# A change to a kernel

A Trainium2 kernel in raw Bass for eight cores. Each change is traced through the code before it is run; then its result is given, and at the end why.

## The inputs

From the reference program:

~~~python
D_MODEL = 1024
BATCH = 8
SEQ = 4096
DEPTH = 1
CHUNK = 64
MEM_LEN = 256
GLA_HEADS = 4
GLA_DK = D_MODEL // 2
GLA_DV = D_MODEL
GLA_HDK = GLA_DK // GLA_HEADS
GLA_HDV = GLA_DV // GLA_HEADS
GLA_GATE_RANK = 16
GLA_GATE_TEMP = 16.0
POOL_WINDOWS = (2, 4, 8, 16)
POOL_GROUPS = len(POOL_WINDOWS)
POOL_WIDTH = D_MODEL // 2
POOL_GROUP_DIM = POOL_WIDTH // POOL_GROUPS
XA_HEADS = 4
XA_HEAD_DIM = 128
XA_WIDTH = XA_HEADS * XA_HEAD_DIM
N_BRANCH = 3
D_FF = 2816
EPS = 1e-6
IN_SPLITS = (GLA_DK, GLA_DK, GLA_DV, GLA_DV, GLA_GATE_RANK, POOL_WIDTH, XA_WIDTH, N_BRANCH * D_MODEL)
IN_WIDTH = sum(IN_SPLITS)
def setup_inputs(seed: int = 0) -> dict:
    key = jax.random.key(seed)
    ks = jax.random.split(key, 32)
    L = DEPTH
    def dense(k, shape, fan_in):
        return jax.random.normal(k, shape, jnp.float32) * (fan_in ** -0.5)
    def gain(k, n):
        return 1.0 + 0.02 * jax.random.normal(k, (L, n), jnp.float32)
    return {
        "x": jax.random.normal(ks[0], (BATCH, SEQ, D_MODEL), jnp.float32),
        "mem": jax.random.normal(ks[1], (BATCH, MEM_LEN, D_MODEL), jnp.float32),
        "ffn1_pre_g": gain(ks[2], D_MODEL),
        "ffn1_w_in": dense(ks[3], (L, D_MODEL, 2 * D_FF), D_MODEL),
        "ffn1_w_out": dense(ks[4], (L, D_FF, D_MODEL), D_FF),
        "ffn1_post_g": gain(ks[5], D_MODEL),
        "mix_pre_g": gain(ks[6], D_MODEL),
        "w_in": dense(ks[7], (L, D_MODEL, IN_WIDTH), D_MODEL),
        "w_fu": dense(ks[8], (L, GLA_GATE_RANK, GLA_DK), GLA_GATE_RANK),
        "b_f": 0.1 * jax.random.normal(ks[9], (L, GLA_DK), jnp.float32),
        "gla_norm_g": gain(ks[10], GLA_DV),
        "w_pool": dense(ks[11], (L, POOL_GROUPS, POOL_GROUP_DIM, POOL_GROUP_DIM), POOL_GROUP_DIM),
        "pool_scale": gain(ks[12], POOL_WIDTH),
        "mem_norm_g": gain(ks[13], D_MODEL),
        "w_mem_kv": dense(ks[14], (L, D_MODEL, 2 * XA_WIDTH), D_MODEL),
        "w_up_gla": dense(ks[15], (L, GLA_DV, D_MODEL), GLA_DV),
        "w_up_pool": dense(ks[16], (L, POOL_WIDTH, D_MODEL), POOL_WIDTH),
        "w_up_xattn": dense(ks[17], (L, XA_WIDTH, D_MODEL), XA_WIDTH),
        "w_o": dense(ks[18], (L, D_MODEL, D_MODEL), D_MODEL),
        "mix_post_g": gain(ks[19], D_MODEL),
        "ffn2_pre_g": gain(ks[20], D_MODEL),
        "ffn2_w_in": dense(ks[21], (L, D_MODEL, 2 * D_FF), D_MODEL),
        "ffn2_w_out": dense(ks[22], (L, D_FF, D_MODEL), D_FF),
        "ffn2_post_g": gain(ks[23], D_MODEL),
        "final_g": gain(ks[24], D_MODEL),
    }
~~~

## The kernel

This version passes the check below. Parts that the changes do not touch are left out, as marked.

~~~python
import numpy as np
from contextlib import ExitStack
import concourse.bass as bass
import concourse.mybir as mybir
from concourse.bass_utils import run_bass_kernel_spmd
F32 = mybir.dt.float32
BF16 = mybir.dt.bfloat16
AF = mybir.ActivationFunctionType
ALU = mybir.AluOpType
AX = mybir.AxisListType
D = 1024
S_LEN = 4096
T = 1024
U = 512
NT = S_LEN // T
NB = U // 128
DFF = 2816
FC = DFF // 128
MEM = 256
INW = 7184
EPS = 1e-6
NSLOT = 5
# ... lines 23 to 25 left out
NX = 12
# ... lines 27 to 33 left out
    def tick(self, *name):
        self.n += 1
        if name:
            self[name if len(name) > 1 else name[0]] = self.n
        return 1
# ... lines 39 to 74 left out
def emit(nc, P, A, V, ntiles):
    def din(name, shape):
        return nc.dram_tensor(name, shape, F32, kind="ExternalInput").ap()
    x = din("x", [S_LEN, D])
    mem = din("mem", [MEM, D])
    W = {
        "w1_in": din("ffn1_w_in", [D, 2 * DFF]), "w1_out": din("ffn1_w_out", [DFF, D]),
        "w2_in": din("ffn2_w_in", [D, 2 * DFF]), "w2_out": din("ffn2_w_out", [DFF, D]),
# ... lines 83 to 89 stand in the diff
    W["up_pool"] = din("w_up_pool", [512, D])
    W["up_xattn"] = din("w_up_xattn", [512, D])
    W["w_o"] = din("w_o", [D, D])
    gains = {n: din(n, [D]) for n in ("ffn1_pre_g", "ffn1_post_g", "mix_pre_g", "mix_post_g",
                                      "ffn2_pre_g", "ffn2_post_g", "final_g", "mem_norm_g")}
    gng_d = din("gng", [128, 8])
# ... lines 96 to 101 stand in the diff
        def sb(name, shape, dt):
            return es.enter_context(nc.sbuf_tensor(name, shape, dt))
        def sem(name):
            return es.enter_context(nc.semaphore(name))
        xres = sb("xres", [128, NX, D], F32)
# ... lines 107 to 116 stand in the diff
        ssx = sb("ssx", [128, 3, NB], F32)
        rsp = sb("rsp", [128, NB], F32)
# ... lines 119 to 122 left out
        mask = sb("mask", [128, U], BF16)
        gng = sb("gng_t", [128, 8], F32)
# ... lines 125 to 136 stand in the diff
        den = sb("den", [128, 2, 4], F32)
        rden = sb("rden", [128, 2, 4], F32)
        uT2 = sb("uT", [128, FC * T], BF16)
        uT = uT2[:].rearrange("p (j t) -> p j t", j=FC)
        lo = [0]
        def part(n):
            a = uT2[:, lo[0]:lo[0] + n]
            lo[0] += n
            return a
        oreg = part(8192)
# ... lines 147 to 153 stand in the diff
        qT = part(2048).rearrange("p (h t) -> p h t", h=4)
        kreg = part(4096)
        kt = kreg[:, 0:2048].rearrange("p (b d) -> p b d", b=4)
# ... lines 157 to 171 left out
        osq = hbuf[:].rearrange("p b (j t) -> p b j t", j=8)
# ... lines 173 to 175 left out
        psb = [es.enter_context(nc.psum_tensor(f"ps{i}", [128, 512], F32)) for i in range(8)]
        def psum16(i):
            return psb[i][:].bitcast(BF16)
        pe_done = sem("pe_done")
        act_done = sem("act_done")
        dve_done = sem("dve_done")
        const_in = sem("const_in")
        ident_in = sem("ident_in")
        wpool_in = sem("wpool_in")
# ... lines 185 to 193 left out
        def kept_at(slab):
            if slab[0] == "up_xattn" or slab[0] == "w_in" and slab[3] >= 4112 + 2048:
# ... lines 196 to 201 stand in the diff
        for i, slab in enumerate(plan):
            if slab[0] != "kv":
# ... lines 204 to 209 stand in the diff
            return gain_in[n % NG], 16 * (n // NG + 1)
# ... lines 211 to 218 left out
        def xslot(u, b):
            return (u * NB + b) % NX
# ... lines 221 to 234 left out
        def out_bank(stage, n, b):
            if stage == "mix":
                return (4 + 4 * n + b) % 8
            return (bank_base(stage, 0) + 4 - 4 * n + b) % 8
        def sync_program(sp):
            def load_gain(n):
                if n >= NG:
                    sp.wait_ge(dve_done, V["gain used", n - NG])
                i = n % NG
                sp.dma_start(out=gbuf[:, i, :], in_=gains[gplan[n]].partition_broadcast(128)).then_inc(gain_in[i], 16)
            def load_x(n):
                s = n % NX
                if n >= NX:
                    sp.wait_ge(*y_fill((n - NX) // NB, (n - NX) % NB))
                sp.dma_start(out=xres[:, s, :], in_=x[n * 128:(n + 1) * 128, :]).then_inc(x_in[s], 16)
# ... lines 250 to 254 left out
            def keep_weights(upto):
                while stored[0] < min(upto, len(plan)):
                    i = stored[0]
                    stored[0] += 1
                    slab = plan[i]
                    if slab not in kept or kept[slab][1] != i:
                        continue
                    c = kept[slab][0]
                    _, k0, nk, c0, nc_ = slab
                    if c >= NSTORE:
                        sp.wait_ge(w_kept[c % NSTORE], 16 * (c // NSTORE))
                    sp.wait_ge(*slot_fill(i))
# ... lines 267 to 282 stand in the diff
            load_gain(1)
            first = 0
            for m in range(ntiles):
# ... lines 286 to 290 left out
                if m == 0:
                    for n in (8, 9, 10, 11):
# ... lines 293 to 298 stand in the diff
                first += ffn[0]
                keep_weights(first + 12)
# ... lines 301 to 305 left out
                if m + 1 < ntiles:
                    load_gain(gain_no(m, "pre1_next"))
                first += ffn[1]
# ... lines 309 to 314 stand in the diff
                            load_x(n0 + b - 1 + NX)
                    if n0 + 3 + NX < nblocks:
                        load_x(n0 + 3 + NX)
            for n in range(max(0, nblocks - NX), nblocks):
                sp.wait_ge(*y_fill(n // NB, n % NB))
            for c in range(max(0, len(kept) - NSTORE), len(kept)):
                sp.wait_ge(w_kept[c % NSTORE], 16 * (c // NSTORE + 1))
        def pool_program(pool):
            for i, slab in enumerate(plan):
# ... lines 324 to 331 left out
                if i <= i_first:
                    src = W[name][k0 * 128:(k0 + nk) * 128, c0:c0 + nc_].rearrange("(k p) n -> p k n", p=128)
                else:
                    pool.wait_ge(w_kept[c % NSTORE], 16 * (c // NSTORE + 1))
                    src = wscr[c, :, 0:nk * nc_].rearrange("p (k n) -> p k n", k=nk)
# ... lines 337 to 343 stand in the diff
            def next_slab():
                i = slab[0]
                slab[0] += 1
                return wring[:, i % NSLOT], i
            def mm(out, lhsT, rhs, start, stop):
                return pe.matmul(out, lhsT=lhsT, rhs=rhs, start=start, stop=stop)
# ... lines 350 to 374 left out
            def hidden(m, f):
# ... lines 376 to 389 left out
                for i, (h, g, j) in enumerate(chunks[f]):
# ... lines 391 to 423 left out
                    if kv and i in (8, 9):
                        pe.wait_ge(act_done, A["hT", st, u1, i - 6])
                        transposes("mem", 0, i - 8, i - 2)
                    if kv and h == 1 and g in (2, 3) and jj == 3:
                        slab[0] = ib + 1
                        if g == 2:
                            keys(6)
# ... lines 431 to 438 stand in the diff
                        pe.wait_ge(*slot_fill(i))
# ... lines 440 to 464 left out
            def ffn_out(m, f):
# ... lines 466 to 488 left out
                def between_b(n, s, b):
                    if not more:
                        return
                    if n == 0 and s == 2 and b in (1, 3):
                        for b2 in (b - 1, b):
# ... lines 494 to 500 stand in the diff
                pv = ("ffn1", 2 * m + 1) if h == 0 else ("mix", 2 * m)
                nx = ("mix", 2 * m + 1) if h == 0 else ("ffn2", 2 * m)
                bk = [psb[(4 + i) % 8] for i in range(8)]
                def project(bank, wr, jj, name, *key):
                    for k in range(8):
                        mk = mm(bk[bank][:], wr[:, k, jj * 128:(jj + 1) * 128], hT[:, k, c0:c0 + U], k == 0, k == 7)
                    mk.then_inc(pe_done, P.tick(name, u, *key))
                def project_t(bank, wr, b, name, *key):
                    for k in range(8):
                        mk = mm(bk[bank][:], hT[:, k, c0 + b * 128:c0 + (b + 1) * 128], wr[:, k, 0:512], k == 0, k == 7)
                    mk.then_inc(pe_done, P.tick(name, u, *key))
# ... lines 512 to 515 left out
                for b in range(NB):
# ... lines 517 to 526 stand in the diff
                for hh in range(4):
                    prev_freed(1 + hh)
# ... lines 529 to 535 stand in the diff
                forget(0, 0)
                pe.wait_ge(*slot_fill(iq))
# ... lines 538 to 567 left out
                def read_memory(b, bank):
                    pe.wait_ge(act_done, A["PT", u, b])
                    for hh in range(4):
                        for mc in range(2):
                            mk = mm(bk[bank][:, hh * 128:(hh + 1) * 128], Vt[:, mc, hh * 128:(hh + 1) * 128],
                                    PT[:, 2 * hh + mc, :], mc == 0, mc == 1)
                    mk.then_inc(pe_done, P.tick("av", u, b))
                def after(*key):
                    pe.wait_ge(act_done, A[key])
# ... lines 577 to 633 left out
                after("v", u, 3, 0)
                project_t(4, wv, 2, "v", 2, 1)
# ... lines 636 to 652 stand in the diff
                def gate_out(c):
                    if c % 4 == 0:
                        wg[0], ig[0] = next_slab()
                        pe.wait_ge(*slot_fill(ig[0]))
                    if c == 0:
                        pe.wait_ge(dve_done, V["kT", u, 1])
                    elif c == 1:
                        after("kt", u)
                    else:
                        after("sg", u, c - 2)
                    project(4 + c % 2, wg[0], c % 4, "g", c)
                    P["slab used", ig[0]] = P.n
                def update(c):
                    p0 = 64 * (c % 2)
                    for hh in range(4):
                        if hh % 2 == 0:
                            if c >= 2:
                                pe.wait_ge(dve_done, V["st32", u, c - 2, hh + 1])
                            elif c == 0 and hh:
                                after("pm", u, 0)
                            elif c == 1:
                                after("pm", u, (1, 3)[hh // 2])
                        mk = mm(bk[2 * (c % 2) + hh // 2][:, (hh % 2) * 256:(hh % 2 + 1) * 256],
                                kt[p0:p0 + 64, c // 2, hh * 128:(hh + 1) * 128],
                                v_tm[p0:p0 + 64, c // 2, hh * 256:(hh + 1) * 256], True, True)
                        if hh % 2:
                            mk.then_inc(pe_done, P.tick("U", u, c, hh // 2))
# ... lines 680 to 700 left out
                after("av", u, 3)
                pool_map(3, 3)
# ... lines 703 to 712 stand in the diff
                for jg in range(2):
                    for i in (1, 2, 0):
                        src, nk = ups[i]
                        wrg, ig = next_slab()
                        wru, iu = next_slab()
                        for jj in range(4):
# ... lines 719 to 744 left out
                            mk.then_inc(pe_done, P.tick("y", u, n))
                            P["slab used", iu] = P.n
                            if n == 0:
                                for hh in range(4):
                                    if hh < 2:
# ... lines 750 to 757 stand in the diff
                                    mk.then_inc(pe_done, P.tick("oss", u, hh))
# ... lines 759 to 774 left out
        def act_program(act):
# ... lines 776 to 781 left out
            def dumped():
                if last_dump[0]:
                    act.wait_ge(act_done, last_dump[0])
            def square_out(stage, u, n, b):
                act.wait_ge(pe_done, P["out", stage, u, n, b])
                dumped()
                act.activation(out=dump[:, 0:512], in_=psb[out_bank(stage, n, b)][:], func=AF.Square,
                               accum_out=ssp[:, n, b:b + 1]).then_inc(act_done, A.tick("ssp", stage, u, n, b))
# ... lines 790 to 796 stand in the diff
                q = 4.0 if stage != "mix" else 1.0
                act.wait_ge(dve_done, V["ssq", stage, u])
                act.activation(out=rsp[:], in_=ssq[:], func=AF.Ln, scale=q / D, bias=q * EPS).then_inc(
                    act_done, A.tick("lnp", stage, u))
                act.wait_ge(act_done, A["lnp", stage, u])
                act.activation(out=rsp[:], in_=rsp[:], func=AF.Exp, scale=-0.5).then_inc(act_done, A.tick("rsp", stage, u))
            def rstd_x(stage, u, b0, b1, col):
                act.wait_ge(act_done, A["ssx", stage, u, b1 - 1])
                act.activation(out=rsx[:, col, b0:b1], in_=ssx[:, col, b0:b1], func=AF.Ln, scale=1.0 / D, bias=EPS).then_inc(
                    act_done, A.tick("lnx", stage, u, b0))
                act.wait_ge(act_done, A["lnx", stage, u, b0])
                act.activation(out=rsx[:, col, b0:b1], in_=rsx[:, col, b0:b1], func=AF.Exp, scale=-0.5).then_inc(
                    act_done, A.tick("rsx", stage, u, b0))
                for b in range(b0, b1):
                    A["rsx of", stage, u, b] = A.n
# ... lines 812 to 826 left out
            def hidden(m, f):
# ... lines 828 to 839 left out
                for i in range(len(chunks[f])):
                    silu(f, m, i)
                    if kv:
                        if i == 0:
                            for b in range(NB):
                                pre(st, u1, b)
                            rstd_x(st, u1, 0, 4, 0)
                        if i == 5:
# ... lines 848 to 854 stand in the diff
                        if i in (8, 9):
# ... lines 856 to 881 left out
            def ffn_out(m, f):
# ... lines 883 to 909 left out
                if f == 2 and more:
                    for b in range(NB):
                        pre(nxt, un + 1, b)
                    rstd_x(nxt, un + 1, 0, 4, 0)
# ... lines 914 to 923 stand in the diff
                nx, un = ("mix", 2 * m + 1) if h == 0 else ("ffn2", 2 * m)
                cn = U if h == 0 else 0
                bk = [psb[(4 + i) % 8] for i in range(8)]
                def evac(out, bank, name, *key, func=AF.Copy, scale=1.0):
                    act.wait_ge(pe_done, P[(name, u) + key])
                    act.activation(out=out, in_=bk[bank][:], func=func, scale=scale).then_inc(
# ... lines 930 to 936 stand in the diff
                        act_done, A.tick("sp", u, b))
# ... lines 938 to 960 left out
                def pooled(g, bank):
                    if g == 0:
# ... lines 963 to 971 stand in the diff
                    pre(nx, un, hh)
                rstd_x(nx, un, 0, 4, 0)
# ... lines 974 to 1020 left out
                act.wait_ge(pe_done, P["kt", u, 0])
                act.activation(out=kt[:, 0:2, :].rearrange("p b d -> p (b d)"), in_=psum16((4 + 5) % 8), func=AF.Copy).then_inc(
                    act_done, A.tick("kt", u))
                for g, bank in enumerate((1, 2, 6, 3)):
                    evac(mixedT[:, g, :], bank, "pm", g, func=AF.Identity, scale=psc[:, g:g + 1])
# ... lines 1026 to 1031 stand in the diff
                                       func=AF.Copy).then_inc(act_done, A.tick("st16", u, c, h2))
                def silu_g(c):
                    act.wait_ge(pe_done, P["g", u, c])
                    act.activation(out=sgT[:, c, :], in_=bk[4 + c % 2][:], func=AF.Silu).then_inc(
# ... lines 1036 to 1053 left out
                for n in range(24):
# ... lines 1055 to 1057 left out
                    act.activation(out=sigt[:, n % 2, :], in_=bk[2 * (n % 4)][:], func=AF.Sigmoid).then_inc(
                        act_done, A.tick("sig", u, n))
# ... lines 1060 to 1072 stand in the diff
                hidden(m, 1)
                ffn_out(m, 1)
# ... lines 1075 to 1078 left out
        def dve_program(dve):
# ... lines 1080 to 1088 left out
            def take_out(stage, u, n, b):
# ... lines 1090 to 1093 left out
                dve.tensor_tensor(out=ybuf[:, b, n * 512:(n + 1) * 512], in0=psb[out_bank(stage, n, b)][:],
                                  in1=gbuf[:, gain % NG, n * 512:(n + 1) * 512], op=ALU.mult).then_inc(
                    dve_done, V.tick("y", stage, u, n, b))
                V["gain used", gain] = V.n
            def sum_squares(stage, u):
# ... lines 1099 to 1107 stand in the diff
            def final(u, b):
                gain = gain_no(u // 2, "final")
# ... lines 1110 to 1117 left out
            def mem_norm():
                dve.wait_ge(*gain_fill(1))
                dve.wait_ge(act_done, A["rsx", "mem", 0, 0])
                for b in range(2):
                    dve.wait_ge(pe_done, P["tr", "ffn1", 1, b])
                    dve.scalar_tensor_tensor(out=hbuf[:, b, :], in0=xres[:, 8 + b, :], scalar=rsx[:, 2, b:b + 1],
# ... lines 1124 to 1129 stand in the diff
                base = bank_base(st, m)
                kv = m == 0 and f == 1
# ... lines 1132 to 1138 left out
                for i, (h, g, j) in enumerate(chunks[f]):
                    dve.wait_ge(pe_done, P["hid b", f, m, i])
                    dve.wait_ge(act_done, A["sa", f, m, i])
                    dve.tensor_tensor(out=uT[:, j, h * U:(h + 1) * U], in0=satmp[:, i % 2, :],
                                      in1=psb[(base + 2 * (i % 3) + 1) % 8][:], op=ALU.mult).then_inc(
                        dve_done, V.tick("u", f, m, i))
                    if kv:
                        if i == 0:
                            for b in range(NB):
# ... lines 1148 to 1153 stand in the diff
                        post(pv, up, 3)
                    if f == 2 and i in (2, 3):
# ... lines 1156 to 1160 left out
            def ffn_out(m, f):
# ... lines 1162 to 1181 left out
                    take_out(st, u1, 0, b)
                if f == 2 and more:
# ... lines 1184 to 1195 stand in the diff
                pv, up = ("ffn1", 2 * m + 1) if h == 0 else ("mix", 2 * m)
                nx, un = ("mix", 2 * m + 1) if h == 0 else ("ffn2", 2 * m)
# ... lines 1198 to 1209 stand in the diff
                        dve.tensor_reduce(out=nmax[:, b % 2, 2 * i:2 * i + 2],
                                          in_=bk[bank][:].rearrange("p (h n) -> p h n", h=2), axis=AX.X, op=ALU.max,
# ... lines 1212 to 1221 left out
                def pool(g):
# ... lines 1223 to 1236 left out
                    dve.scalar_tensor_tensor(out=mixedT[:, g, :], in0=src[:, 16:n], scalar=0.5 ** (g + 1),
                                             in1=pT_ext[:, g, 16:n], op0=ALU.mult, op1=ALU.subtract).then_inc(
                        dve_done, V.tick("mixed", u, g))
                    if u == 0:
# ... lines 1241 to 1247 stand in the diff
                        dve.tensor_tensor(out=mixedT[:, g, 0:16], in0=headf[:], in1=pT_ext[:, g, 16:32],
                                          op=ALU.subtract).then_inc(dve_done, V.tick("head", g))
                        V["mixed", u, g] = V.n
                def scan(hh):
                    dve.wait_ge(dve_done, V["la", u, hh])
                    dve.tensor_tensor_scan(out=la[:, hh, ::-1], data0=mask[:, ::-1], data1=la[:, hh, ::-1], initial=0.0,
                                           op0=ALU.mult, op1=ALU.add).then_inc(dve_done, V.tick("scan", u, hh))
                def keys(hh, bank):
                    dve.wait_ge(act_done, A["mult", u, hh])
                    dve.memset(la[:, hh, 63:U:64], 1.0).then_inc(dve_done, V.tick("ends", u, hh))
                    dve.wait_ge(pe_done, P["k", u, hh])
                    dve.wait_ge(dve_done, V["ends", u, hh])
                    dve.tensor_tensor(out=kT[:, hh, :], in0=bk[bank][:], in1=la[:, hh, :], op=ALU.mult).then_inc(
                        dve_done, V.tick("kT", u, hh))
# ... lines 1262 to 1272 stand in the diff
                forget_in(0)
                dve.wait_ge(dve_done, V["post", pv, up, 3])
# ... lines 1275 to 1377 left out
                for b in range(NB):
# ... lines 1379 to 1387 stand in the diff
            dve.memset(mask[:, 63:U:64], 0.0).then_inc(dve_done, V.tick())
# ... lines 1389 to 1425 left out
def _consts():
    ident = np.eye(128, dtype=np.float32)
    invc = np.zeros((4, 16), np.float32)
# ... lines 1429 to 1449 stand in the diff
        m[n] = f(inputs[n][0])
# ... lines 1451 to 1457 left out
~~~

## The check

Each version is built for the chip and then run in the instruction-level simulator with its race detector on. The run must end, and the outputs must be finite and agree with the reference within bounds. A version can fail by a data race, a semaphore race, a deadlock, NaN or inf, wrong values, a read of memory that it has not written, or a refusal by the build. The simulator fills memory that was never written with NaN and refuses most reads of bytes that still belong to an earlier tile.

## Change 1, to the kernel above

~~~diff
--- before.py
+++ after.py
@@ -83,7 +83,7 @@
         "w_in": din("w_in", [D, INW]),
     }
     w_fu = din("w_fu", [16, 512])
-    b_f = din("b_f", [1, 512])
+    b_f = din("b_f", [128, 4])
     w_pool = din("w_pool", [4, 128, 128])
     W["kv"] = din("w_mem_kv", [D, D])
     W["up_gla"] = din("w_up_gla", [D, D])
@@ -96,6 +96,7 @@
     psc_d = din("psc", [128, 4])
     c_ident = din("c_ident", [128, 128])
     c_invc = din("c_invc", [64])
+    c_sel = din("c_sel", [128, 3])
     y = nc.dram_tensor("y", [S_LEN, D], F32, kind="ExternalOutput").ap()
     wscr = nc.dram_tensor("wscr", [NSCR, 128, 8 * 512], BF16, kind="Internal").ap()
     with ExitStack() as es:
@@ -107,10 +108,9 @@
         gbuf = sb("gbuf", [128, NG, D], F32)
         hT = sb("hT", [128, 8, T], BF16)
         wring = sb("wring", [128, NSLOT, 8, 512], BF16)
-        wflow = sb("wflow", [128, 8, 16], BF16)
+        wflow = sb("wflow", [128, 8, 128], BF16)
         hbuf = sb("hbuf", [128, 4, D], BF16)
         ybuf = sb("ybuf", [128, 4, D], F32)
-        dump = sb("dump", [128, D], BF16)
         satmp = sb("satmp", [128, 2, U], F32)
         ssp = sb("ssp", [128, 2, NB], F32)
         ssq = sb("ssq", [128, NB], F32)
@@ -125,12 +125,14 @@
         psc = sb("psc_t", [128, 4], F32)
         invc = sb("invc", [128, 4, 16], F32)
         wpool = sb("wpool", [128, 4, 128], BF16)
-        wfu_aug = sb("wfu_aug", [128, 512], F32)
+        wfs = sb("wfs", [128, 512], BF16)
+        nbf = sb("nbf", [128, 4], F32)
         KT = sb("KT", [128, 4, MEM], BF16)
         Vt = sb("Vt", [128, 2, 512], BF16)
         state32 = sb("state32", [128, 4, 256], F32)
         state16 = sb("state16", [128, 2, 4, 256], BF16)
         dec = sb("dec", [128, 4, 8], F32)
+        dump = state16[:, 0, :, :].rearrange("p h v -> p (h v)")
         headf = sb("headf", [128, 16], F32)
         hist = sb("hist", [128, 4, 16], F32)
         nmax = sb("nmax", [128, 2, 4], F32)
@@ -147,7 +149,8 @@
         oT = oreg.bitcast(F32).rearrange("p (j t) -> p j t", j=8)
         la = oreg[:, 0:4096].bitcast(F32).rearrange("p (h t) -> p h t", h=4)
         Pexp = oreg[:, 4096:6144].bitcast(F32).rearrange("p (h n) -> p h n", h=4)
-        flow_aug = oreg[:, 4096:5120].bitcast(F32)
+        flow_s = oreg[:, 4096:4608]
+        flow_r = oreg[:, 4608:5632].bitcast(F32)
         Pn = oreg[:, 6144:7168].rearrange("p (h n) -> p h n", h=4)
         PT = oreg[:, 7168:8192].rearrange("p (c t) -> p c t", c=8)
         mergedT = oreg[:, 0:4096].rearrange("p (j t) -> p j t", j=8)
@@ -196,6 +199,8 @@
                 return 1
             if slab[0] == "up_gla" or slab[0] == "w_in" and 4112 <= slab[3] < 4112 + 1024:
                 return 2
+            if slab[0] == "w1_in" and slab[3] % DFF < 12 * 128 or slab[0] == "w2_in" and slab[3] % DFF < 4 * 128:
+                return 1
             return 0
         kept = {}
         used = {}
@@ -204,6 +209,11 @@
                 if used.get(slab, 0) == kept_at(slab):
                     kept[slab] = (len(kept), i)
                 used[slab] = used.get(slab, 0) + 1
+        w_f32, w_rest = xres[:, 10, 0:512], xres[:, 10, 512:1024]
+        w_parts = [xres[:, 11, 256 * i:256 * (i + 1)].bitcast(BF16) for i in range(3)]
+        w_sel = xres[:, 11, 768:771]
+        w_low = xres[:, 11, 776:840].bitcast(BF16).rearrange("p (k n) -> p k n", k=8)
+        consts = 16 * 13
         def slot_fill(i):
             return w_in_slot[i % NSLOT], 16 * (i // NSLOT + 1)
         def gain_fill(n):
@@ -267,16 +277,19 @@
                     sp.dma_start(out=wscr[c, :, 0:nk * nc_].rearrange("p (k n) -> p k n", k=nk),
                                  in_=wring[:, i % NSLOT, 0:nk, 0:nc_]).then_inc(w_kept[c % NSTORE], 16)
             sp.dma_start(out=identf, in_=c_ident).then_inc(ident_in, 16)
-            for b in range(NB):
+            load_x(0)
+            load_gain(0)
+            for b in range(1, NB):
                 load_x(b)
-            load_gain(0)
             sp.wait_ge(*slot_fill(1))
             for b in range(NB, 2 * NB):
                 load_x(b)
             for dst, src in ((gng[:], gng_d), (psc[:], psc_d),
                              (invc[:].rearrange("p g t -> p (g t)"), c_invc.partition_broadcast(128)),
-                             (wfu_aug[0:16, :], w_fu), (wfu_aug[16:17, :], b_f)):
+                             (nbf[:], b_f), (w_sel, c_sel)):
                 sp.dma_start(out=dst, in_=src).then_inc(const_in, 16)
+            for g in range(8):
+                sp.dma_start(out=w_f32[16 * g:16 * (g + 1), :], in_=w_fu).then_inc(const_in, 16)
             keep_weights(4)
             for b in range(2):
                 sp.dma_start(out=xres[:, 8 + b, :], in_=mem[b * 128:(b + 1) * 128, :]).then_inc(x_in[8 + b], 16)
@@ -293,6 +306,8 @@
                         if n < nblocks:
                             if n < 10:
                                 sp.wait_ge(dve_done, V["hb", "mem", 0, n - 8])
+                            else:
+                                sp.wait_ge(dve_done, V["wfs"])
                             load_x(n)
                 load_gain(gain_no(m, "pre_mix"))
                 load_gain(gain_no(m, "post_mix"))
@@ -309,6 +324,8 @@
                 keep_weights(first)
                 for h in range(2):
                     n0 = (2 * m + h) * NB
+                    if h == 1:
+                        keep_weights(first + 4)
                     for b in range(NB):
                         store_y(n0 + b)
                         if b and n0 + b - 1 + NX < nblocks:
@@ -337,7 +354,7 @@
                 pool.dma_start(out=dst, in_=src).then_inc(w_in_slot[i % NSLOT], 16)
                 if i == 9:
                     pool.dma_start(out=wpool[:], in_=w_pool.rearrange("g c d -> c g d")).then_inc(wpool_in, 16)
-                    pool.dma_start(out=wflow[:], in_=W["w_in"][:, 3072:3088].rearrange("(k p) n -> p k n", p=128)).then_inc(
+                    pool.dma_start(out=w_low, in_=W["w_in"][:, 3072:3088].rearrange("(k p) n -> p k n", p=128)).then_inc(
                         wpool_in, 16)
         def pe_program(pe):
             slab = [0]
@@ -431,8 +448,21 @@
                         else:
                             values(6)
                 slab[0] = no[len(no) - 1][1] + 1
-            def out_proj(stage, u, src, nkc, col0, first_free, second_free, between):
-                for n in range(2):
+            def out_last(stage, u, src, nkc, col0, second_free):
+                slabs = [next_slab() for k0 in range(0, nkc, 8)]
+                for b in range(NB):
+                    second_free(b)
+                    for k in range(nkc):
+                        wr, i = slabs[k // 8]
+                        if b == 0 and k % 8 == 0:
+                            pe.wait_ge(*slot_fill(i))
+                        m = mm(psb[out_bank(stage, 1, b)][:], src[:, k, col0 + b * 128:col0 + (b + 1) * 128],
+                               wr[:, k % 8, 0:512], k == 0, k == nkc - 1)
+                    m.then_inc(pe_done, P.tick("out", stage, u, 1, b))
+                for wr, i in slabs:
+                    P["slab used", i] = P.n
+            def out_proj(stage, u, src, nkc, col0, first_free, second_free, between, halves=2):
+                for n in range(halves):
                     for k0 in range(0, nkc, 8):
                         nk = min(8, nkc - k0)
                         wr, i = next_slab()
@@ -494,7 +524,9 @@
                             pe.wait_ge(dve_done, V["y", st, u0, 1, b2])
                             transposes(nxt[0], nxt[1], b2, out_bank(st, 1, b2))
                 out_proj(st, u0, uT, FC, 0, free_a0, free_a1, lambda n, s, b: None)
-                out_proj(st, u1, uT, FC, U, free_b0, free_b1, between_b)
+                out_proj(st, u1, uT, FC, U, free_b0, free_b1, between_b, 2 if more else 1)
+                if not more:
+                    out_last(st, u1, uT, FC, U, free_b1)
             def mixer(m, h):
                 u = 2 * m + h
                 c0 = h * U
@@ -517,10 +549,10 @@
                     pe.wait_ge(act_done, A["hT", "mix", u, b])
                 if u == 0:
                     pe.wait_ge(wpool_in, 32)
-                    pe.wait_ge(const_in, 16 * 5)
+                    pe.wait_ge(dve_done, V["wfs"])
                 prev_freed(0)
                 for k in range(8):
-                    mk = mm(bk[0][0:16, :], wflow[:, k, :], hT[:, k, c0:c0 + U], k == 0, k == 7)
+                    mk = mm(bk[0][:], wflow[:, k, :], hT[:, k, c0:c0 + U], k == 0, k == 7)
                 mk.then_inc(pe_done, P.tick("flow", u))
                 wr, i = next_slab()
                 pe.wait_ge(*slot_fill(i))
@@ -529,7 +561,7 @@
                     project(1 + hh, wr, hh, "xq", hh)
                 P["slab used", i] = P.n
                 def forget(hh, bank):
-                    mm(bk[bank][:], wfu_aug[0:17, hh * 128:(hh + 1) * 128], flow_aug[0:17, :], True, True).then_inc(
+                    mm(bk[bank][:], wfs[:, hh * 128:(hh + 1) * 128], flow_s, True, True).then_inc(
                         pe_done, P.tick("f", u, hh))
                 wq, iq = next_slab()
                 pe.wait_ge(dve_done, V["flow", u])
@@ -636,17 +668,17 @@
                 after("v", u, 0, 1)
                 project_t(7, wv, 3, "v", 3, 1)
                 P["slab used", iv] = P.n
-                read_memory(2, 1)
                 wk, ik = next_slab()
                 pe.wait_ge(*slot_fill(ik))
                 after("v", u, 1, 1)
                 project(5, wk, 0, "k", 0)
+                read_memory(2, 1)
                 probs_t(3, 2)
                 after("v", u, 2, 1)
                 project(4, wk, 1, "k", 1)
-                read_memory(3, 3)
                 after("v", u, 3, 1)
                 project(7, wk, 2, "k", 2)
+                read_memory(3, 3)
                 project(0, wk, 3, "k", 3)
                 P["slab used", ik] = P.n
                 wg, ig = [None], [None]
@@ -703,10 +735,14 @@
                 after("kt", u)
                 update(0)
                 for c in range(7):
-                    if c == 3:
-                        pe.wait_ge(dve_done, V["kt", u])
-                    update(c + 1)
-                    gate_out(c + 1)
+                    if c == 0:
+                        gate_out(1)
+                        update(1)
+                    else:
+                        if c == 3:
+                            pe.wait_ge(dve_done, V["kt", u])
+                        update(c + 1)
+                        gate_out(c + 1)
                     read_state(c)
                 ups = {1: (mixedT, 4), 2: (xqT, 4), 0: (ogT, 8)}
                 n = 0
@@ -750,8 +786,8 @@
                                         after("sg", u, 6 + hh)
                                     else:
                                         pe.wait_ge(dve_done, V["oT", u, 9 - hh])
-                                    if hh == 0:
-                                        after("osq", u, 7)
+                                    if hh % 2 == 0:
+                                        after("osq", u, 7, hh // 2)
                                     for e in range(2):
                                         mk = mm(bk[4 + hh][:].rearrange("p (b t) -> p b t", b=4), ones_bf[:],
                                                 osq[:, :, 2 * hh + e, :], e == 0, e == 1)
@@ -790,7 +826,7 @@
                 last_dump[0] = A.n
             def square_x(stage, u, b, col):
                 dumped()
-                act.activation(out=dump[:], in_=xres[:, xslot(u, b), :], func=AF.Square,
+                act.activation(out=dump, in_=xres[:, xslot(u, b), :], func=AF.Square,
                                accum_out=ssx[:, col, b:b + 1]).then_inc(act_done, A.tick("ssx", stage, u, b))
                 last_dump[0] = A.n
             def rstd_post(stage, u):
@@ -848,7 +884,7 @@
                             for b in range(2):
                                 act.wait_ge(x_in[8 + b], 16)
                                 dumped()
-                                act.activation(out=dump[:], in_=xres[:, 8 + b, :], func=AF.Square,
+                                act.activation(out=dump, in_=xres[:, 8 + b, :], func=AF.Square,
                                                accum_out=ssx[:, 2, b:b + 1]).then_inc(act_done, A.tick("ssx", "mem", 0, b))
                                 last_dump[0] = A.n
                             rstd_x("mem", 0, 0, 2, 2)
@@ -914,10 +950,16 @@
                 if f == 2 and not more:
                     for b in range(NB):
                         square_out(st, u1, 1, b)
-                    rstd_post(st, u1)
-                    for b in range(NB):
+                        if b == 0:
+                            act.wait_ge(dve_done, V["ssq", st, u1])
+                        act.wait_ge(act_done, A["ssp", st, u1, 1, b])
+                        act.activation(out=rsp[:, b:b + 1], in_=ssp[:, 1, b:b + 1], func=AF.Ln, scale=4.0 / D,
+                                       bias=ssq[:, b:b + 1]).then_inc(act_done, A.tick("lnp", st, u1, b))
+                        act.wait_ge(act_done, A["lnp", st, u1, b])
+                        act.activation(out=rsp[:, b:b + 1], in_=rsp[:, b:b + 1], func=AF.Exp, scale=-0.5).then_inc(
+                            act_done, A.tick("rsp", st, u1, b))
                         final_square(u1, b)
-                    rstd_x("final", u1, 0, 4, 1)
+                        rstd_x("final", u1, b, b + 1, 1)
             def mixer(m, h):
                 u = 2 * m + h
                 pv, up = ("ffn1", 2 * m + 1) if h == 0 else ("mix", 2 * m)
@@ -930,7 +972,7 @@
                         act_done, A.tick(name, u, *key))
                 def forget(b):
                     act.wait_ge(dve_done, V["fm", u, b])
-                    act.activation(out=la[:, b, :], in_=la[:, b, :], func=AF.Exp, scale=-1.0).then_inc(
+                    act.activation(out=la[:, b, :], in_=la[:, b, :], func=AF.Exp).then_inc(
                         act_done, A.tick("ef", u, b))
                     act.wait_ge(act_done, A["ef", u, b])
                     act.activation(out=la[:, b, :], in_=la[:, b, :], func=AF.Ln, bias=1.0).then_inc(
@@ -963,9 +1005,11 @@
                         act.wait_ge(dve_done, V["history in", u])
                     evac(pT_ext[:, g, 16:16 + U], bank, "p", g)
                 if u == 0:
-                    act.wait_ge(const_in, 16 * 5)
+                    act.wait_ge(const_in, consts)
                 for b in range(NB):
                     square_out(pv, up, 1, b)
+                act.wait_ge(pe_done, P["flow", u])
+                act.activation(out=flow_s, in_=bk[0][:], func=AF.Copy).then_inc(act_done, A.tick("flow", u))
                 rstd_post(pv, up)
                 for hh in range(4):
                     evac(xqT[:, hh, :], 1 + hh, "xq", hh, func=AF.Identity, scale=QS)
@@ -1026,6 +1070,8 @@
                 def state_copy(c):
                     if c >= 2:
                         act.wait_ge(pe_done, P["O", u, c - 2])
+                    elif c == 0:
+                        dumped()
                     for h2 in range(2):
                         act.wait_ge(dve_done, V["st32", u, c, 2 * h2 + 1])
                         act.activation(out=state16[:, c % 2, 2 * h2:2 * h2 + 2, :], in_=state32[:, 2 * h2:2 * h2 + 2, :],
@@ -1060,13 +1106,15 @@
                 for b in range(NB):
                     square_out("mix", u, 0, b)
             def square_o(u, c):
-                act.wait_ge(dve_done, V["oT", u, c])
-                act.activation(out=osq[:, c // 2, :, (c % 2) * 64:(c % 2) * 64 + 64],
-                               in_=oT[:, :, c * 64:(c + 1) * 64], func=AF.Square).then_inc(
-                    act_done, A.tick("osq", u, c))
+                for e in range(2) if c == 7 else (None,):
+                    j0, j1 = (0, 8) if e is None else (4 * e, 4 * e + 4)
+                    act.wait_ge(dve_done, V["oT", u, c] if e is None else V["oT", u, c, e])
+                    act.activation(out=osq[:, c // 2, j0:j1, (c % 2) * 64:(c % 2) * 64 + 64],
+                                   in_=oT[:, j0:j1, c * 64:(c + 1) * 64], func=AF.Square).then_inc(
+                        act_done, A.tick("osq", u, c) if e is None else A.tick("osq", u, c, e))
             for b in range(NB):
                 pre("ffn1", 0, b)
-            rstd_x("ffn1", 0, 0, 4, 0)
+                rstd_x("ffn1", 0, b, b + 1, 0)
             for b in range(NB):
                 evac_hT("ffn1", 0, b, b, hT, 0)
             for m in range(ntiles):
@@ -1099,9 +1147,9 @@
                 dve.wait_ge(act_done, A["ssp", stage, u, 1, 3])
                 dve.tensor_tensor(out=ssq[:], in0=ssp[:, 0, :], in1=ssp[:, 1, :], op=ALU.add).then_inc(
                     dve_done, V.tick("ssq", stage, u))
-            def post(stage, u, b):
+            def post(stage, u, b, alone=False):
                 s = xslot(u, b)
-                dve.wait_ge(act_done, A["rsp", stage, u])
+                dve.wait_ge(act_done, A["rsp", stage, u, b] if alone else A["rsp", stage, u])
                 dve.wait_ge(dve_done, V["y", stage, u, 1, b])
                 dve.scalar_tensor_tensor(out=xres[:, s, :], in0=ybuf[:, b, :], scalar=rsp[:, b:b + 1], in1=xres[:, s, :],
                                          op0=ALU.mult, op1=ALU.add).then_inc(dve_done, V.tick("post", stage, u, b))
@@ -1124,6 +1172,32 @@
                                              in1=gbuf[:, 1, :], op0=ALU.mult, op1=ALU.mult).then_inc(
                         dve_done, V.tick("hb", "mem", 0, b))
                 V["gain used", 1] = V.n
+            def split_forget():
+                dve.wait_ge(const_in, consts)
+                dve.wait_ge(wpool_in, 32)
+                dve.tensor_copy(out=wflow[:].rearrange("p k (g n) -> p k g n", g=8),
+                                in_=w_low.unsqueeze(2).to_broadcast([128, 8, 8, 16])).then_inc(dve_done, V.tick("wflow"))
+                dve.tensor_scalar(out=w_parts[0], in0=w_f32, scalar1=-1.0, scalar2=None, op0=ALU.mult).then_inc(
+                    dve_done, V.tick("w part", 0))
+                dve.wait_ge(dve_done, V["w part", 0])
+                dve.scalar_tensor_tensor(out=w_rest, in0=w_f32, scalar=-1.0, in1=w_parts[0], op0=ALU.mult,
+                                         op1=ALU.subtract).then_inc(dve_done, V.tick("w rest", 0))
+                for i in (1, 2):
+                    dve.wait_ge(dve_done, V["w rest", i - 1])
+                    dve.tensor_copy(out=w_parts[i], in_=w_rest).then_inc(dve_done, V.tick("w part", i))
+                    dve.wait_ge(dve_done, V["w part", i])
+                    if i == 1:
+                        dve.tensor_tensor(out=w_rest, in0=w_rest, in1=w_parts[1], op=ALU.subtract).then_inc(
+                            dve_done, V.tick("w rest", 1))
+                dve.tensor_scalar(out=nbf[:], in0=nbf[:], scalar1=-1.0, scalar2=None, op0=ALU.mult).then_inc(
+                    dve_done, V.tick("nbf"))
+                dve.tensor_scalar(out=wfs[:], in0=w_parts[0], scalar1=w_sel[:, 0:1], scalar2=None, op0=ALU.mult).then_inc(
+                    dve_done, V.tick("w placed", 0))
+                for i in (1, 2):
+                    dve.wait_ge(dve_done, V["w placed", i - 1])
+                    dve.scalar_tensor_tensor(out=wfs[:], in0=w_parts[i], scalar=w_sel[:, i:i + 1], in1=wfs[:], op0=ALU.mult,
+                                             op1=ALU.add).then_inc(dve_done, V.tick("w placed", i))
+                V["wfs"] = V.n
             def hidden(m, f):
                 st = f"ffn{f}"
                 u1 = 2 * m + 1
@@ -1148,6 +1222,8 @@
                                 norm_pre(st, u1, b)
                         if i == 6:
                             mem_norm()
+                        if i == 20:
+                            split_forget()
                         continue
                     if i == 0:
                         post(pv, up, 2)
@@ -1184,12 +1260,12 @@
                     for b in range(NB):
                         norm_pre(nxt, un + 1, b)
                 if not more:
+                    dve.wait_ge(act_done, A["ssp", st, u1, 0, 3])
+                    dve.tensor_scalar(out=ssq[:], in0=ssp[:, 0, :], scalar1=4.0 / D, scalar2=4.0 * EPS, op0=ALU.mult,
+                                      op1=ALU.add).then_inc(dve_done, V.tick("ssq", st, u1))
                     for b in range(NB):
                         take_out(st, u1, 1, b)
-                    sum_squares(st, u1)
-                    for b in range(NB):
-                        post(st, u1, b)
-                    for b in range(NB):
+                        post(st, u1, b, True)
                         final(u1, b)
             def mixer(m, h):
                 u = 2 * m + h
@@ -1198,12 +1274,12 @@
                 bk = [psb[(4 + i) % 8] for i in range(8)]
                 def forget_in(b):
                     dve.wait_ge(pe_done, P["f", u, b])
-                    dve.tensor_scalar(out=la[:, b, :], in0=bk[(0, 5)[b % 2]][:], scalar1=-30.0, scalar2=None,
-                                      op0=ALU.max).then_inc(dve_done, V.tick("fm", u, b))
+                    dve.tensor_scalar(out=la[:, b, :], in0=bk[(0, 5)[b % 2]][:], scalar1=nbf[:, b:b + 1],
+                                      scalar2=30.0, op0=ALU.add, op1=ALU.min).then_inc(dve_done, V.tick("fm", u, b))
                 def forget_out(b):
                     dve.wait_ge(act_done, A["sp", u, b])
-                    dve.scalar_tensor_tensor(out=la[:, b, :], in0=bk[(0, 5)[b % 2]][:], scalar=-1.0, in1=la[:, b, :],
-                                             op0=ALU.mult, op1=ALU.max).then_inc(dve_done, V.tick("la", u, b))
+                    dve.scalar_tensor_tensor(out=la[:, b, :], in0=bk[(0, 5)[b % 2]][:], scalar=nbf[:, b:b + 1],
+                                             in1=la[:, b, :], op0=ALU.add, op1=ALU.max).then_inc(dve_done, V.tick("la", u, b))
                 def largest(b, b0, b1):
                     dve.wait_ge(pe_done, P["s", u, b])
                     for i, bank in enumerate((b0, b1)):
@@ -1241,7 +1317,7 @@
                         if g:
                             dve.wait_ge(dve_done, V["head", g - 1])
                         else:
-                            dve.wait_ge(const_in, 16 * 5)
+                            dve.wait_ge(const_in, consts)
                         dve.tensor_tensor(out=headf[:], in0=src[:, 16:32], in1=invc[:, g, :], op=ALU.mult).then_inc(
                             dve_done, V.tick("head part", g))
                         dve.wait_ge(dve_done, V["head part", g])
@@ -1262,11 +1338,15 @@
                 for b in range(NB):
                     take_out(pv, up, 1, b)
                 sum_squares(pv, up)
-                dve.memset(flow_aug[0:32, :], 1.0).then_inc(dve_done, V.tick("ones", u))
+                dve.wait_ge(act_done, A["flow", u])
+                dve.tensor_tensor(out=flow_r[64:128, :], in0=bk[0][64:128, :], in1=flow_s[64:128, :],
+                                  op=ALU.subtract).then_inc(dve_done, V.tick("flow rest", u))
+                dve.wait_ge(dve_done, V["flow rest", u])
+                dve.tensor_copy(out=flow_s[64:128, :], in_=flow_r[64:128, :]).then_inc(dve_done, V.tick("flow part", u))
+                dve.wait_ge(dve_done, V["flow part", u])
+                dve.tensor_tensor(out=flow_s[96:128, :], in0=flow_r[96:128, :], in1=flow_s[96:128, :],
+                                  op=ALU.subtract).then_inc(dve_done, V.tick("flow", u))
                 post(pv, up, 0)
-                dve.wait_ge(dve_done, V["ones", u])
-                dve.wait_ge(pe_done, P["flow", u])
-                dve.tensor_copy(out=flow_aug[0:16, :], in_=bk[0][0:16, :]).then_inc(dve_done, V.tick("flow", u))
                 post(pv, up, 1)
                 post(pv, up, 2)
                 post(pv, up, 3)
@@ -1379,9 +1459,12 @@
                     take_out("mix", u, 0, b)
             def take_o(u, c, bk):
                 dve.wait_ge(pe_done, P["O", u, c])
-                dve.tensor_copy(out=oT[:, :, c * 64:(c + 1) * 64],
-                                in_=bk[7 - c % 2][:].rearrange("p (j t) -> p j t", j=8)).then_inc(
-                    dve_done, V.tick("oT", u, c))
+                for e in range(2) if c == 7 else (None,):
+                    j0, j1 = (0, 8) if e is None else (4 * e, 4 * e + 4)
+                    dve.tensor_copy(out=oT[:, j0:j1, c * 64:(c + 1) * 64],
+                                    in_=bk[7 - c % 2][:, j0 * 64:j1 * 64].rearrange("p (j t) -> p j t", j=j1 - j0)).then_inc(
+                        dve_done, V.tick("oT", u, c) if e is None else V.tick("oT", u, c, e))
+                V["oT", u, c] = V.n
             dve.memset(ones_bf[:], 1.0).then_inc(dve_done, V.tick())
             dve.memset(mask[:], 1.0).then_inc(dve_done, V.tick("mask"))
             dve.wait_ge(dve_done, V["mask"])
@@ -1429,21 +1512,25 @@
     for g in range(4):
         w = 2 ** (g + 1)
         invc[g] = 1.0 / np.minimum(np.arange(1, 17), w)
-    return ident, invc.reshape(64)
+    sel = np.zeros((8, 16, 3), np.float32)
+    for g, part in enumerate((0, 1, 2, None, 0, 1, 0, 1)):
+        if part is not None:
+            sel[g, :, part] = 1.0
+    return ident, invc.reshape(64), sel.reshape(128, 3)
 def make_in_map(inputs, bidx):
     f = lambda a: np.ascontiguousarray(np.asarray(a, dtype=np.float32))
-    ident, invc = _consts()
+    ident, invc, sel = _consts()
     m = {
         "x": f(inputs["x"][bidx]), "mem": f(inputs["mem"][bidx]),
         "ffn1_w_in": f(inputs["ffn1_w_in"][0]), "ffn1_w_out": f(inputs["ffn1_w_out"][0]),
         "ffn2_w_in": f(inputs["ffn2_w_in"][0]), "ffn2_w_out": f(inputs["ffn2_w_out"][0]),
-        "w_in": f(inputs["w_in"][0]), "w_fu": f(inputs["w_fu"][0]), "b_f": f(inputs["b_f"][0]).reshape(1, 512),
+        "w_in": f(inputs["w_in"][0]), "w_fu": f(inputs["w_fu"][0]), "b_f": f(np.asarray(inputs["b_f"][0]).reshape(4, 128).T),
         "w_pool": f(inputs["w_pool"][0]), "w_mem_kv": f(inputs["w_mem_kv"][0]),
         "w_up_gla": f(inputs["w_up_gla"][0]), "w_up_pool": f(inputs["w_up_pool"][0]),
         "w_up_xattn": f(inputs["w_up_xattn"][0]), "w_o": f(inputs["w_o"][0]),
         "gng": f(np.asarray(inputs["gla_norm_g"][0]).reshape(8, 128).T),
         "psc": f(np.asarray(inputs["pool_scale"][0]).reshape(4, 128).T),
-        "c_ident": ident, "c_invc": invc,
+        "c_ident": ident, "c_invc": invc, "c_sel": sel,
     }
     for n in ("ffn1_pre_g", "ffn1_post_g", "mix_pre_g", "mix_post_g", "ffn2_pre_g", "ffn2_post_g", "final_g",
               "mem_norm_g"):
~~~

### Trace

1. The diff, hunk by hunk.
- `b_f` becomes [128, 4] and `c_sel` [128, 3] is new.
- `wflow` widens to [128, 8, 128]; `dump` becomes a view of `state16[:, 0]`; `wfu_aug` is replaced by `wfs` (BF16) and `nbf`.
- `flow_aug` becomes `flow_s` (`oreg` 4096:4608) and `flow_r` (4608:5632 as F32).
- `kept_at` returns 1 for the first four column groups of `w1_in` and the first of `w2_in`.
- Staging views are placed in `xres` slots 10 and 11; `consts = 16 * 13`.
- SP: x and gain loads reordered, eight `w_fu` copies, a wait on `V["wfs"]` before loads 10 and 11, and `keep_weights(first + 4)`.
- Pool: the low weights go to `w_low`.
- PE: `out_last`, the 128-row flow matmul, the bf16 `forget`, `read_memory` moved, `gate_out(1)` before `update(1)`, split `osq` waits.
- ACT: the flow copy, `dumped()` in `state_copy(0)`, a per-block last tail, split `square_o`, per-block first `rstd_x`.
- DVE: `split_forget`, per-block tail, new forget arithmetic, flow splitting, split `take_o`.
- Host: the selector and the transposed `b_f`.

2. Space and staging indices. Per partition, 2048 (`dump`) and 2048 (`wfu_aug`) bytes go; 1024 (`wfs`), 16 (`nbf`) and 1792 (`wflow`) come. SBUF shrinks. In slot 11, `w_parts` take F32 columns 0:768, `w_sel` 768:771, `w_low` 776:840 (128 bf16 = 8 × 16). Nothing overlaps, and each bitcast part has 512 elements.

3. Is the constant count right? The `for dst, src` list has five entries and the `w_fu` loop eight, so 13 DMAs reach 208, which is `consts`. Every waiter asks for the full total, so partial completions cannot satisfy it.

4. Can x loads overwrite staging still in use? `load_x(10)` and `load_x(11)` follow `sp.wait_ge(dve_done, V["wfs"])`, and `V["wfs"]` is the count after the last `w placed`. That count includes the `wflow` copy and every read of `w_f32` and `w_sel`. The `mem` rows use slots 8 and 9 only. Closed for the printed users. Where `identf` lies is left out.

5. `split_forget` by hand. Part 0 is bf16(-w). The rest is -w minus part 0, after the wait on `"w part", 0`. At i=1, part 1 is copied after `"w rest", 0`, and the rest is reduced after `"w part", 1`. At i=2, the copy waits `"w rest", 1`. `"w placed", 0` starts `wfs`, and each later addition waits for the one before. `nbf` is negated before `"w placed", 0`, so a wait on that count covers it. Broadcasting [128, 8, 1, 16] to [128, 8, 8, 16] fits the `wflow` view.

6. Does `split_forget` deadlock at i == 20? It waits for `wpool_in`, whose DMAs follow pool slab 9. Slab 9 takes slot 4, so slab 4 must be used up. DVE issues `V.tick("u", f, m, 20)` before blocking. Chunk banks go by `i % 3`, so chunks 21, 22 and 23 need only DVE chunks 18, 19 and 20. The key and value slabs follow `h == 1 and g in (2, 3) and jj == 3`, which fits group 2 ending at chunk 15. Slab 4 (columns 512 onward) then ends there, and PE can reach it. The exact chunk list is left out.

7. Does SP, blocked on `wfs`, hold back slots? The first eight `w1_in` slabs are now kept at use 1, so at m=0 their slots need no store. Slabs 5 to 9 replace slabs 0 to 4 freely. At m=1, `keep_weights(first + 4)` covers the first four before `store_y` of h=1 can block. The next four are stored by a later call; their slots return only at `first + 9` to `first + 12`. Whether a gain load blocks SP that long depends on `NG`, which is left out. Scratch numbering still follows plan order.

8. Is `dump` over `state16[:, 0]` ordered? Entering a unit, `state_copy(0)` calls `dumped()`, which orders the copy after the last square. Chunks 2, 4 and 6 write the same half after the O wait. The next printed dump is `square_out("mix", u, 0, b)`, which waits for `P["out", ...]`. PE issued that after its O matmuls, and the Trainium skill's TensorE page says matmuls complete in program order. `pre(nx, un, hh)` comes before the state copies in ACT order. Both directions close.

9. Flow. `wflow` repeats 16 columns eight times, so `bk[0][:]` holds flow in all eight groups. ACT writes the high part after `P["flow", u]`, which follows PE's earlier reads of `uT`. DVE waits `A["flow", u]`, forms the rest on 64:128, rounds it, then makes 96:128 the third part, with a wait at each step. The two SBUF inputs of the last subtraction both start at 96, the same quadrant. The selector gives high×(0,1,2), zero, middle×(0,1), low×(0,1).

10. Could the flow exchange stall or collide? ACT copies flow before `rstd_post`, and DVE forms `ssq` before waiting for `A["flow", u]`. Neither needs the other's later work. ACT and DVE read bank `bk[0]` one after the other, and PE's `forget(0, 0)` waits for the final DVE tick. `flow_r` lies within the `Pexp` range, as `flow_aug` did; its last read comes before that tick.

11. Forget sign. The bank now holds -w·f and `nbf` holds -b. `forget_in` gives min(-z, 30), then exp and ln(1+·). `forget_out` takes max(-z, that), matching the old max(-bank, ·). `reshape(4, 128).T` puts head b in column b. Each DVE op has one PSUM tensor input.

12. PE reorders. `gate_out(1)` needs `kt`, already waited before `update(0)`, and writes bank 5, while `update(1)` writes 2 and 3. Memory reads now follow `k` 0 and `k` 2. This is safe only if ACT evacuates `("v", 1, 1)` before `av` 2 and `("v", 3, 1)` before `av` 3. That ACT order is left out; no printed line shows a cycle.

13. Split `osq`. At c=7, `take_o` makes e=0 for rows 0:4 and e=1 for 4:8; each square waits for its own half. Heads 0 and 1 need rows 0:4, heads 2 and 3 rows 4:8, which is `hh // 2`. `V["oT", u, 7]` is restored as the later count, so bank 6 is protected.

14. The last tail. `out_last` holds three slabs of a five-slot ring; its 22 k-steps use 8, 8 and 6 of them, and each block has its own bank. DVE makes `ssq = 4/D·ssp0 + 4·EPS` before any second half; ACT adds `4/D·ssp1` through the bias, so the variance matches. Per block the chain is square, rsp, post, final square, rsx, final, with no backward wait. `A["rsx of", ...]` is set per block; the reader in `final` and the startup `norm_pre` are left out.

15. Weighing. No printed line shows a fault. The riskiest new access is the `dump` view over `state16[:, 0]`, closed by `dumped()` at c == 0 and the `P["out", ...]` wait. Residual risk lies in the unseen ACT order, gain depth and chunk list, where a deadlock would be likeliest. The forecast is a pass.

Verdict before the run: it passes the check (chance of passing: 77 in 100).

### Result

The version passed the check. It also gave the right result on a Trainium2 chip.

## Why change 1 passed

A near version failed with a data race:

~~~text
PsumBankConflict: PSUM bank conflict (core 0): DVE READ(ps2) and the earlier Activation READ(ps2) both use PSUM bank 2, partitions 0-31, and nothing orders them: the earlier instruction is Activation instruction #217 and engine DVE is only synchronized with Activation instructions through #215.
Prior Instruction I-2048 : ACT Activation out=[dt.bfloat16@hbuf_set+3136:[[4096, 128], [128, 8], [1, 64]]] in=[dt.float32@ps2_set:[[512, 128], [1, 512]], 0, 1, 0] func=ActivationFunctionType.Square  update:S[act_done]++1
Current Instruction I-6780 : DVE TensorCopy out=[dt.float32@uT_set+448:[[11264, 128], [512, 8], [1, 64]]] in=[dt.float32@ps2_set:[[512, 128], [1, 512]]]  update:S[dve_done]++1
~~~

From that version to this one (the hunks that bear on the fault; one other is left out):

~~~diff
--- before.py
+++ after.py
@@ -1107,12 +1107,10 @@
                     square_out("mix", u, 0, b)
             def square_o(u, c):
-                if c < 7:
-                    act.wait_ge(dve_done, V["oT", u, c])
-                    src = oT[:, :, c * 64:(c + 1) * 64]
-                else:
-                    act.wait_ge(pe_done, P["O", u, c])
-                    src = psb[(4 + 7 - c % 2) % 8][:].rearrange("p (j t) -> p j t", j=8)
-                act.activation(out=osq[:, c // 2, :, (c % 2) * 64:(c % 2) * 64 + 64], in_=src, func=AF.Square).then_inc(
-                    act_done, A.tick("osq", u, c))
+                for e in range(2) if c == 7 else (None,):
+                    j0, j1 = (0, 8) if e is None else (4 * e, 4 * e + 4)
+                    act.wait_ge(dve_done, V["oT", u, c] if e is None else V["oT", u, c, e])
+                    act.activation(out=osq[:, c // 2, j0:j1, (c % 2) * 64:(c % 2) * 64 + 64],
+                                   in_=oT[:, j0:j1, c * 64:(c + 1) * 64], func=AF.Square).then_inc(
+                        act_done, A.tick("osq", u, c) if e is None else A.tick("osq", u, c, e))
             for b in range(NB):
                 pre("ffn1", 0, b)
@@ -1462,7 +1460,10 @@
             def take_o(u, c, bk):
                 dve.wait_ge(pe_done, P["O", u, c])
-                dve.tensor_copy(out=oT[:, :, c * 64:(c + 1) * 64],
-                                in_=bk[7 - c % 2][:].rearrange("p (j t) -> p j t", j=8)).then_inc(
-                    dve_done, V.tick("oT", u, c))
+                for e in range(2) if c == 7 else (None,):
+                    j0, j1 = (0, 8) if e is None else (4 * e, 4 * e + 4)
+                    dve.tensor_copy(out=oT[:, j0:j1, c * 64:(c + 1) * 64],
+                                    in_=bk[7 - c % 2][:, j0 * 64:j1 * 64].rearrange("p (j t) -> p j t", j=j1 - j0)).then_inc(
+                        dve_done, V.tick("oT", u, c) if e is None else V.tick("oT", u, c, e))
+                V["oT", u, c] = V.n
             dve.memset(ones_bf[:], 1.0).then_inc(dve_done, V.tick())
             dve.memset(mask[:], 1.0).then_inc(dve_done, V.tick("mask"))
~~~

The near version broke at the last chunk, c = 7, in the mixer's tail. `take_o` reads `bk[7 - c % 2]`, which is `bk[6]`, that is `psb[2]`. In the near version `square_o` for c = 7 read that same bank after waiting only for `P["O", u, c]`, the event on which DVE also waits. The two reads were therefore siblings with no order between them.

The message shows that pair. The Square reads `ps2` into `hbuf` offset 3136 = 3 × 1024 + 64, the `osq` place of c = 7. The TensorCopy reads `ps2` into `uT` offset 448 = 7 × 64. DVE had synchronized with Activation only through #215, not #217.

This version squares from `oT` in SBUF after `act.wait_ge(dve_done, ... V["oT", u, c, e])`. DVE alone reads the bank, and each square follows its own half's copy. `V["oT", u, c] = V.n` still makes PE's write to `bk[6]` at hh = 2 wait for the second copy.

The deciding rule comes from the message and the Trainium skill's PSUM page: two engines on one bank and quadrant must be ordered, two reads included. That page reports a hardware error and mostly wrong data for such reads; no chip run of the near version is shown.

The trace in hindsight. Step 13 decided the case: each square waits for its own half's copy, and bank 6 stays protected until the later count. It did not name the two-reader collision that the near version hit, and step 15 ranked the `dump` view as riskier. Steps 6, 7, 12 and 14 rested on left-out lines: the chunk and slab list, `NG`, the ACT order around `av`, and the readers in `final` and `norm_pre`. The pass settles that none of these deadlocked or raced in the simulator; the chip run gave the right result too.

To carry over. When an engine is moved to read a PSUM bank directly, or back to an SBUF copy, list every other engine that reads that bank and find the wait that orders the two; a shared wait on the producing matmul orders neither reader against the other.
